# A change to a kernel

A Trainium2 kernel in Tile. Each change is traced through the code before it is run; then its result is given, and at the end why.

## The inputs

From the reference program:

~~~python
D_MODEL = 1024
BATCH = 1
SEQ = 512
DEPTH = 1
PLE_DIM = 256
N_ATT_HEADS = 8
ATT_HEAD_DIM = 64
ATT_WIDTH = N_ATT_HEADS * ATT_HEAD_DIM
KV_RANK = 128
N_IDX_HEADS = 8
IDX_HEAD_DIM = 64
TOPK_MAX = 256
Q_BLOCK = 128
D_CONV = 512
CONV_GROUPS = 8
CONV_K = 3
D_FF = 2816
FFN_CONV_K = 3
N_BRANCHES = 2
LN_EPS = 1e-5
DEEPNORM_ALPHA = (2.0 * DEPTH) ** 0.25
DEEPNORM_BETA = (8.0 * DEPTH) ** -0.25
IN_SPLITS = (ATT_WIDTH, KV_RANK, N_IDX_HEADS * IDX_HEAD_DIM, IDX_HEAD_DIM, N_IDX_HEADS,
             D_CONV, D_CONV, D_CONV, D_MODEL, D_MODEL)
IN_WIDTH = sum(IN_SPLITS)
kernel_name = "hybrid_dsa_shortconv_convffn_deepnorm_ple"
_drawn_inputs = setup_inputs
def setup_inputs(seed: int = 0) -> dict:
    key = jax.random.key(seed)
    ks = iter(jax.random.split(key, 40))
    f32 = jnp.float32
    def nrm(shape, scale):
        return jax.random.normal(next(ks), shape, f32) * scale
    def gain(shape):
        return 1.0 + 0.02 * jax.random.normal(next(ks), shape, f32)
    def bias(shape):
        return 0.02 * jax.random.normal(next(ks), shape, f32)
    L = DEPTH
    beta = DEEPNORM_BETA
    return {
        "x": jax.random.normal(next(ks), (BATCH, SEQ, D_MODEL), f32),
        "p": jax.random.normal(next(ks), (DEPTH, BATCH, SEQ, PLE_DIM), f32),
        "ln_emb_g": gain((D_MODEL,)),
        "ln_emb_b": bias((D_MODEL,)),
        "w_in": nrm((L, D_MODEL, IN_WIDTH), D_MODEL ** -0.5),
        "b_gate": bias((L, N_BRANCHES, D_MODEL)),
        "kv_norm_g": gain((L, KV_RANK)),
        "w_uk": nrm((L, N_ATT_HEADS, KV_RANK, ATT_HEAD_DIM), KV_RANK ** -0.5),
        "w_uv": nrm((L, N_ATT_HEADS, KV_RANK, ATT_HEAD_DIM), KV_RANK ** -0.5 * beta),
        "k_idx_ln_g": gain((L, IDX_HEAD_DIM)),
        "k_idx_ln_b": bias((L, IDX_HEAD_DIM)),
        "mix_conv_w": nrm((L, CONV_K, D_CONV), CONV_K ** -0.5),
        "mix_conv_b": bias((L, D_CONV)),
        "w_br_att": nrm((L, ATT_WIDTH, D_MODEL), ATT_WIDTH ** -0.5 * beta),
        "w_br_conv": nrm((L, D_CONV, D_MODEL), D_CONV ** -0.5 * beta),
        "w_o": nrm((L, D_MODEL, D_MODEL), D_MODEL ** -0.5 * beta),
        "ln1_g": gain((L, D_MODEL)),
        "ln1_b": bias((L, D_MODEL)),
        "w_ffn_up": nrm((L, D_MODEL, 2 * D_FF), D_MODEL ** -0.5),
        "ffn_conv_w": nrm((L, FFN_CONV_K, 2 * D_FF), FFN_CONV_K ** -0.5),
        "ffn_conv_b": bias((L, 2 * D_FF)),
        "w_ffn_down": nrm((L, D_FF, D_MODEL), D_FF ** -0.5 * beta),
        "w_ple_gate": nrm((L, D_MODEL, D_MODEL), D_MODEL ** -0.5),
        "b_ple_gate": bias((L, D_MODEL)),
        "w_ple": nrm((L, PLE_DIM, D_MODEL), PLE_DIM ** -0.5 * beta),
        "ln2_g": gain((L, D_MODEL)),
        "ln2_b": bias((L, D_MODEL)),
    }
def setup_inputs(seed=0):
    import zlib
    import numpy as np
    out = dict(_drawn_inputs(seed))
    spreads = {}
    factors = {'ln_emb_g': 2.675,
     'ln_emb_b': 2.842,
     'b_gate': 8.0,
     'kv_norm_g': 8.0,
     'w_uk': 3.701,
     'w_uv': 2.835,
     'k_idx_ln_g': 8.0,
     'k_idx_ln_b': 8.0,
     'mix_conv_b': 38.811,
     'w_br_att': 2.845,
     'ln1_g': 2.821,
     'ln1_b': 2.809,
     'ffn_conv_b': 7.129,
     'b_ple_gate': 64.0,
     'ln2_g': 7.835,
     'ln2_b': 7.848}
    for name, (base, spread) in spreads.items():
        noise = np.random.default_rng([zlib.crc32(name.encode()), seed]).standard_normal(out[name].shape)
        drawn = base * np.exp(spread * noise) if base else spread * noise
        out[name] = jnp.asarray(drawn.astype(out[name].dtype))
    for name, factor in factors.items():
        out[name] = (out[name] * factor).astype(out[name].dtype)
    return out
~~~

## The kernel

This version passes the check below. Parts that the changes do not touch are left out, as marked.

~~~python
from contextlib import ExitStack
import concourse.bass as bass
import concourse.tile as tile
from concourse import mybir
from concourse._compat import with_exitstack
from concourse.masks import make_identity
F32 = mybir.dt.float32
F32R = mybir.dt.float32r
AF = mybir.ActivationFunctionType
OP = mybir.AluOpType
P = 128
S = 512
D = 1024
NB = S // P
KC = D // P
# ... lines 16 to 29 left out
NV_GATE, NV_MW, NV_MB, NV_FW, NV_FB, NV_EG, NV_EB = 0, 16, 28, 32, 164, 208, 216
NV = 224
class Chunk:
    def __init__(self, k, src, resident=False, lo="v", after=0, cols=1024, lead=None, tile_of=None):
        self.k, self.src, self.resident, self.lo_eng, self.after = k, src, resident, lo, after
        self.cols = slice(*cols) if isinstance(cols, tuple) else slice(0, cols)
        self.lead = k.LEAD if lead is None else lead
        self.tile_of = tile_of
        self.n = k.counter()
        self.need = None
        self.last = -1
    def dma(self):
        if self.tile_of is not None:
            return
        self.raw = self.k.wpool.tile([P, 1024], F32, name=f"wr{self.n}", tag="wr", bufs=self.k.RAW)
        self.k.nc.sync.dma_start(self.raw[:, self.cols], self.src[:, self.cols])
    def split(self):
        k, nc = self.k, self.k.nc
        if self.tile_of is not None:
            self.raw = self.tile_of()
        if self.resident == "halves":
            self.parts = [[k.k2(f"w{x}{self.n}{i}", F32R) for x in "hl"] for i in range(2)]
            for i, (hi, lo) in enumerate(self.parts):
                raw = self.raw[:, 512 * i:512 * i + 512]
                nc.scalar.copy(hi, raw)
                k.low(self.lo_eng, lo, raw, hi)
            return
        if self.resident:
            self.hi = k.k4(f"wh{self.n}", F32R)
            self.lo = k.k4(f"wl{self.n}", F32R)
        else:
            self.hi = k.wpool.tile([P, 1024], F32R, name=f"wh{self.n}", tag="wh", bufs=k.WHL)
            self.lo = k.wpool.tile([P, 1024], F32R, name=f"wl{self.n}", tag="wl", bufs=k.WHL)
        hi, lo, raw = (t[:, self.cols] for t in (self.hi, self.lo, self.raw))
        nc.scalar.copy(hi, raw)
        k.low(self.lo_eng, lo, raw, hi)
    def rows(self, i):
        if self.resident == "halves":
            return self.parts[i]
        return [t[:, 512 * i:512 * i + 512] for t in (self.hi, self.lo)]
class Kern:
    RAW = 4
    WHL = 4
# ... lines 73 to 79 stand in the diff
        self.wpool = ctx.enter_context(tc.tile_pool(name="wpool", bufs=1))
        self.main = ctx.enter_context(tc.tile_pool(name="main", bufs=1))
        self.small = ctx.enter_context(tc.tile_pool(name="small", bufs=1))
        self.psum = ctx.enter_context(tc.tile_pool(name="psum", bufs=1, space=bass.MemoryType.PSUM))
        self.dram = ctx.enter_context(tc.tile_pool(name="dram", bufs=1, space=bass.MemoryType.DRAM))
        ctx.enter_context(tc.manual_schedule())
# ... lines 86 to 88 left out
    def k4(self, name, dt=F32, shape=(P, 1024)):
        return self.main.tile(list(shape), dt, name=name, tag="k4", bufs=self.NK4)
    def new_hT(self, name):
        self.hTt = [self.main.tile([P, 4, 2, S], F32R, name=f"{name}{i}", tag="hT", bufs=2) for i in range(2)]
        self.hT = [self.hTt[c // 4][:, c % 4] for c in range(KC)]
    def put_T(self, b, h, blocks):
        nc = self.nc
        tb = slice(b * P, (b + 1) * P)
        for g in range(2):
            t = self.ps("xT")
# ... lines 99 to 108 left out
    def k2(self, name, dt=F32, shape=(P, 512)):
        return self.main.tile(list(shape), dt, name=name, tag="k2", bufs=8)
    def ps(self, name):
        return self.psum.tile([P, 512], F32, name=f"{name}_{self.counter()}", tag="ps", bufs=8)
    def sm(self, name, shape, dt=F32, bufs=1):
        return self.small.tile(list(shape), dt, name=f"{name}_{self.counter()}", tag=name, bufs=bufs)
    def low(self, eng, lo, raw, hi):
        (self.nc.vector if eng == "v" else self.nc.gpsimd).tensor_tensor(lo, raw, hi.bitcast(F32), op=OP.subtract)
    def evac_split(self, hi, lo, src):
        self.nc.scalar.copy(hi, src)
        self.nc.vector.tensor_tensor(lo, src, hi.bitcast(F32), op=OP.subtract)
# ... lines 120 to 123 left out
        self.nc.gpsimd.tensor_tensor(lo, t, hi.bitcast(F32), op=OP.subtract)
    def mm3(self, out, wh, wl, xh, xl, start, stop):
        t = self.nc.tensor
        t.matmul(out, wh, xh, start=start, stop=False)
        t.matmul(out, wh, xl, start=False, stop=False)
        t.matmul(out, wl, xh, start=False, stop=stop)
    def mm3_pair(self, heads, qs, n):
        for qp, kp in ((0, 0), (0, 1), (1, 0)):
            for o, q, k, half in heads:
                rows = slice(half * 64, half * 64 + 64)
# ... lines 134 to 152 left out
    def ln_aggr(self, st):
# ... lines 154 to 156 left out
        nm = self.sm("nm", [P, 1], bufs=4)
# ... lines 158 to 160 left out
        nc.gpsimd.tensor_tensor(nmr, nm, r, op=OP.mult)
# ... lines 162 to 176 left out
        self.vec = self.sm("vec", [P, NV])
# ... lines 178 to 206 left out
    def start(self):
# ... lines 208 to 232 left out
        def turn(b):
# ... lines 234 to 236 left out
            for c in range(KC):
                at = c % 2 * 256 + b % 2 * P
                nc.tensor.transpose(xT[g][c // 2][:, at:at + P], self.xb[b][:, c * P:(c + 1) * P], self.ident)
        hx = {}
        def affine(g, q):
            t = hx[g, q] = self.k4(f"hx{g}{q}", F32, (P, 4, 256))
            for i in range(4):
                c = 4 * q + i
                src = xT[g][c // 2][:, c % 2 * 256:c % 2 * 256 + 256]
# ... lines 246 to 252 left out
        def low(g, q):
            hi, lo = (self.hTt[q][:, :, i, 256 * g:256 * g + 256] for i in range(2))
            nc.vector.tensor_tensor(lo, hx[g, q], hi.bitcast(F32), op=OP.subtract)
# ... lines 256 to 267 left out
        def wx_split(i, eng):
            raw = self.wx_raw[i // 2][:, i % 2 * 2:i % 2 * 2 + 2]
            nc.scalar.copy(wx[i][:, :, 0], raw)
            eng.tensor_tensor(wx[i][:, :, 1], raw, wx[i][:, :, 0].bitcast(F32), op=OP.subtract)
        def small_proj(b, between=None):
# ... lines 273 to 281 left out
            for c in range(KC):
                nc.tensor.matmul(o[:, :200], self.hT[c][:, 1, tb], w[c][:, :200], start=False, stop=c == KC - 1,
                                 skip_group_check=True)
# ... lines 285 to 396 left out
        for b in range(NB):
            nc.sync.dma_start(self.hdram[b], self.xb[b])
        for i in range(3):
            nc.sync.dma_start(self.pwdram[i], pw[i].rearrange("p b n -> p (b n)"))
        def finish():
            self.ckT = self.k4("ckT", F32R, (P, 2, S))
            self.kiT = self.k4("kiT", F32R, (P, 2, S))
            for b in range(NB):
                small_T(b)
# ... lines 406 to 411 stand in the diff
        for c in range(KC):
            self.mm3(o, w[0][:, c], w[1][:, c], self.hT[c][:, 0, n], self.hT[c][:, 1, n],
                     c == 0, c == KC - 1)
        return o
    def plan(self):
        nc, a = self.nc, self.a
        self.steps = []
        self.chunks = []
        self.preps = {}
        self.own_advance = set()
        self.nd = self.ns = 0
        def chunk(src, **kw):
            c = Chunk(self, src, **kw)
            self.chunks.append(c)
            return c
        def step(fn, ws=()):
            i = len(self.steps)
            for w in ws:
                if w.need is None:
                    w.need = i
                w.last = i
            self.steps.append(fn)
        def wa(i, **kw):
            return chunk(a["w_a"][i], **kw)
# ... lines 436 to 438 left out
            def f():
                o = self.fm(w, LATE, "qi")
                t = self.k4(f"qi{j}", F32R, (P, 2, S - P))
                self.evac_split(t[:, 0], t[:, 1], o)
                self.qiT.append(t)
            return f
        def qatt(j, w):
            def f():
                o = self.fm(w, nm="qa")
                t = self.k4(f"qa{j}", F32R, (P, 2, S))
                self.evac_split_by_pool(f"qac{j}", t[:, 0], t[:, 1], o)
                self.qaT.append(t)
            return f
        self.first_half = []
        def in_halves(fn, w):
            ab = [slice(0, 256), slice(256, S)]
            def first():
# ... lines 456 to 463 left out
        def scores(b, heads):
            SB = (b + 1) * P
# ... lines 466 to 468 left out
            os = self.mm3_pair([(self.ps("raw")[:, :SB], self.qiT[h // 2], self.kiT, h % 2) for h in heads],
# ... lines 470 to 476 left out
        def topk(b):
            SB = (b + 1) * P
# ... lines 479 to 498 left out
        def latent_prep(name):
            def f():
                raw = self.k2(f"{name}_raw")
                nc.scalar.dma_start(raw, a[name])
                w = self.latent_w[name] = self.k4(name, F32R, (P, 2, 512))
                nc.scalar.copy(w[:, 0], raw)
                nc.gpsimd.tensor_tensor(w[:, 1], raw, w[:, 0].bitcast(F32), op=OP.subtract)
# ... lines 506 to 527 left out
        def att_a(g, b):
            SB = (b + 1) * P
            qs = slice(b * P, (b + 1) * P)
            mx = self.sm("mx", [P, 4], bufs=2)
            sums = self.sm("sums", [P, 4], bufs=2)
            pt = [self.k4(f"p{g}_{b}_{i}", F32, (P, 2, S)) for i in range(2)]
            os = []
# ... lines 535 to 552 left out
        def att_b(g, b, pt):
            pv = self.pv.setdefault(g, {})
            for c in range(b + 1):
# ... lines 556 to 563 left out
                at = slice(0, P) if c == b else slice(b % 2 * P, b % 2 * P + P)
# ... lines 565 to 567 left out
                o = self.ps("at")
# ... lines 569 to 584 left out
            def f():
                if n in (5, 9):
                    att_c(n // 9)
                if 0 <= n - 1 < len(seq):
                    g, b = seq[n - 1]
                    att_b(g, b, self.att_state.pop(n - 1))
                if 0 <= n < len(seq):
                    g, b = seq[n]
                    while b not in self.ready:
                        next(self.side)
                    self.att_state[n] = att_a(g, b)
# ... lines 596 to 614 left out
        def cvc(o, j):
            t = self.k2(f"cvc{j}")
            nc.scalar.copy(t, o)
            self.cv["c"] = t
        def cvx(o, j):
            u = self.k2(f"cvu{j}")
            nc.vector.tensor_tensor(u, o, self.cv["c"], op=OP.mult)
            t = self.k2(f"cvt{j}")
            conv_mix(t, u, j)
            self.cv["t"] = t
        def cvb(o, j):
            y = self.k2(f"cvy{j}")
            nc.vector.tensor_tensor(y, o, self.cv["t"], op=OP.mult)
            d = self.k4(f"cvT{j}", F32R, (P, 2, S))
            nc.scalar.copy(d[:, 0], y)
            nc.gpsimd.tensor_tensor(d[:, 1], y, d[:, 0].bitcast(F32), op=OP.subtract)
            self.cvT.append(d)
        fns = dict(c=cvc, x=cvx, b=cvb)
        def conv(kind, j, w):
# ... lines 634 to 658 stand in the diff
                wh, wl = (t.rearrange("p (j k m) -> p j k m", j=2, k=4) for t in (w.hi, w.lo))
                for i in range(2):
                    j = 2 * jj + i
                    s = self.gs[j]
                    o = self.ps("br")
                    for c in range(4):
                        self.mm3(o, wh[:, i, c], wl[:, i, c], src[c][:, 0], src[c][:, 1], c == 0, c == 3)
                    nc.vector.tensor_tensor(s[which], o, s[which], op=OP.mult)
                    if which == 0:
                        nc.vector.tensor_tensor(s[0], s[0], s[1], op=OP.add)
                        d = self.k4(f"mT{j}", F32R, (P, 2, S))
                        nc.scalar.copy(d[:, 0], s[0])
                        nc.gpsimd.tensor_tensor(d[:, 1], s[0], d[:, 0].bitcast(F32), op=OP.subtract)
                        self.mT.append(d)
                        del self.gs[j]
            return f
        def tok_mm(o, w, kk, act, b, start, stop, n=slice(0, 512), check=True):
            tb = slice(b * P, (b + 1) * P)
            wh, wl = (t.rearrange("p (k n) -> p k n", k=2)[:, kk, n] for t in (w.hi, w.lo))
            nc.tensor.matmul(o, act[:, 0, tb], wh, start=start, stop=False, skip_group_check=not check)
            nc.tensor.matmul(o, act[:, 0, tb], wl, start=False, stop=False, skip_group_check=not check)
            nc.tensor.matmul(o, act[:, 1, tb], wh, start=False, stop=stop, skip_group_check=not check)
        def wb(i, **kw):
            return chunk(a["w_b"][i], **kw)
        def and_scores(j, fn):
            def f():
                fn()
                if j < 0:
                    self.small_keys()
                    return
                for b in (3, 2, 1):
                    scores(b, range(2 * j, 2 * j + 2))
# ... lines 691 to 694 left out
        for j in range(4):
            fn = qidx(j, w := wa(j))
            step(and_scores(j - 2, fn) if j else fn, [w])
        for i, (w, kind) in enumerate(early):
            step(and_scores(2 + i, w.second), [w])
            w.need = 0
        def with_att(n, fn):
            i = len(self.steps)
            self.own_advance.add(i)
            def f():
                att_step(n)()
                self.advance(i)
                fn()
            return f
        def and_latent(fn, proj):
            def f():
                fn()
                proj()
# ... lines 713 to 729 stand in the diff
                fn = qatt(o[1], w)
            else:
                w = wa(8 + 3 * o[1] + "cxb".index(o[0]), lo="p" if i else "v")
# ... lines 733 to 742 stand in the diff
            self.hr = []
            ge, be = self.k4("ge"), self.k4("be")
            self.bcast("ln_emb_g", D, ge)
            self.bcast("ln_emb_b", D, be)
            for t in (ge, be):
                nc.scalar.mul(t, t, ALPHA)
            for b in range(NB):
                t = self.k4(f"hr{b}")
                nc.sync.dma_start(t, self.hdram[b])
                self.hr.append(t)
            self.res_affine = ge, be
        def res_affine(b):
            t, (ge, be) = self.hr[b], self.res_affine
            nc.vector.tensor_tensor(t, t, ge, op=OP.mult)
            nc.vector.tensor_tensor(t, t, be, op=OP.add)
        def ln1_load():
# ... lines 759 to 767 stand in the diff
            nc.scalar.copy(self.zps[h, b], self.hr[b][:, 512 * h:512 * h + 512])
        self.preps.setdefault(len(self.steps) - 1, []).append(lambda: [onto(0, b) for b in range(NB)])
        def wo_half0(kk, w):
            def f():
                if kk == 0:
                    ln1_load()
                for i in range(2):
                    for b in range(NB):
                        tok_mm(self.zps[0, b], w, i, self.mT[2 * kk + i], b, False, kk == 3 and i == 1, check=False)
                if kk == 2:
                    onto(1, 0)
                if kk == 3:
                    self.st1 = {}
                    for b in range(NB):
                        self.st1[b] = self.sm("st", [P, 2, 6], bufs=4)
                        nc.vector.bn_stats(self.st1[b][:, 0], self.zps[0, b])
            return f
        def ln1(b):
            z = self.hr[b]
            mv, r, nmr = self.ln_aggr(self.st1[b])
            for h in range(2):
                hs = slice(512 * h, 512 * h + 512)
                nc.vector.scalar_tensor_tensor(z[:, hs], self.zps.pop((h, b)), mv[:, 0:1], self.g1[:, hs],
                                               op0=OP.subtract, op1=OP.mult)
# ... lines 792 to 798 left out
            def f():
                if b < NB - 1:
                    onto(1, b + 1)
                o = self.zps[1, b]
                for kk in range(4):
                    for i in range(2):
                        tok_mm(o, ws[kk], i, self.mT[2 * kk + i], b, False, kk == 3 and i == 1, check=False)
                nc.vector.bn_stats(self.st1[b][:, 1], o)
                ln1(b)
                if b >= 1:
                    ln1_T(b - 1)
# ... lines 810 to 813 left out
        ws = [wb(4 + kk, resident=kk > 1) for kk in range(4)]
        for b in range(NB):
            step(wo_half1(b, ws), ws)
        def ple1(pc, w):
            def f():
                self.pw = [[self.k4(f"pw{h}{i}", F32, (P, 2, 512)) for i in range(2)] for h in range(2)]
                act = [[t.rearrange("p (k t) -> p k t", k=2)[:, k] for t in (pc.hi, pc.lo)] for k in range(2)]
                for b in range(2, NB):
                    tb = slice(b * P, (b + 1) * P)
                    o = self.ps("ple")
                    for k in range(2):
                        wh, wl = (t.rearrange("p (k n) -> p k n", k=2)[:, k] for t in (w.hi, w.lo))
                        self.mm3(o, act[k][0][:, tb], act[k][1][:, tb], wh, wl, k == 0, k == 1)
                    nc.scalar.copy(self.pw[1][b // 2][:, b % 2], o)
            return f
        at_wo = len(self.steps) - 2 * NB
        gate_raw = {}
        def gate_load(u):
            def f():
                gate_raw[u] = [self.k4(f"pgr{u}{i}") for i in range(4)]
                for i, t in enumerate(gate_raw[u]):
                    nc.sync.dma_start(t, a["w_b"][10 + 2 * i + u])
            return f
        def gate_sums(u):
            ra, rb, rc, rd = gate_raw[u]
            return [lambda to=to, x=x, y=y: nc.vector.tensor_tensor(to, x, y, op=OP.add)
                    for to, x, y in ((rd, rc, rd), (rc, ra, rc), (ra, ra, rd), (rb, rb, ra))]
# ... lines 841 to 847 stand in the diff
        at_ple = len(self.steps)
        self.gsum, self.gacc = {}, {}
        def ple_back(i):
            return lambda: nc.sync.dma_start(self.pw[i // 2][i % 2], self.pwdram[i].rearrange("p (b n) -> p b n", b=2))
        for i in range(3):
            self.preps.setdefault(at_ple + 1 + i, []).append(ple_back(i))
        GATE = {"a": ("X", 0, 0), "b": ("Y", 1, 0), "cd": ("Z", None, 0), "acd": ("X", None, 2),
                "abcd": ("Z", 1, 1), "ac": ("X", None, 1), "d": ("X", None, 3)}
        def gate_mm(name, u, w):
            bank, g, n = GATE[name]
            if u == 0 and name in ("a", "b", "cd"):
                self.gacc[bank] = [self.ps("pg") for _ in range(2)]
            for blk, o in enumerate(self.gacc[bank]):
                for i in range(2):
                    c = 2 * u + i
                    wh, wl = w.rows(i)
                    if g is None:
                        xh, xl = (t[:, blk * P:blk * P + P] for t in self.hsum[n][c])
                    else:
                        tb = slice((2 * n + blk) * P, (2 * n + blk) * P + P)
                        xh, xl = (self.hT[4 * g + c][:, k, tb] for k in range(2))
                    first, last = c == 0 and name in ("a", "b", "cd"), c == 3 and name in ("b", "abcd", "d")
# ... lines 870 to 903 left out
            def f():
                if name == "a" and u == 0:
                    self.bpg = self.k4("bpg")
                    self.bcast("b_ple_gate", D, self.bpg)
                gate_mm(name, u, w)
                if name == "a" and u == 0:
                    ln1_T(3)
                    self.row_sums(0)()
                if u == 1:
                    gate_done(name)
# ... lines 914 to 927 left out
        HALF = NF // 2
# ... lines 929 to 948 left out
        def parts(j, g, t):
            i, late = j % HALF, j >= HALF
# ... lines 951 to 953 left out
            first, second = (p["B21"], p["B22"]) if late else (t[:, :256], p["T3"])
# ... lines 955 to 958 left out
        def sums(i, late, p, first, second):
# ... lines 960 to 967 left out
        def last_sums(q):
            n = 4 if q < 2 else HALF - 8
            t1, b22, b21 = (self.part[x][q][:, :n] for x in ("T1", "B22", "B21"))
# ... lines 971 to 975 left out
        def ffn(j, which, w):
            def f():
                o = self.fm(w, nm="ff")
                do_later()
                conv_up(j, which, o)
# ... lines 981 to 983 left out
        EARLY = 15
        wsum = {j: [self.dram.tile([P, 1024], F32, name=f"ws{i}{j}", tag=f"ws{i}{j}") for i in range(2)]
# ... lines 986 to 988 left out
            def f():
                if i == 0:
                    nc.sync.dma_start(wsum[j][0][:, :512], u[:, :512])
                    nc.sync.dma_start(wsum[j][0][:, 512:], g[:, :512])
                else:
                    nc.sync.dma_start(wsum[j][1][:, :512], g[:, 512:])
                    nc.sync.dma_start(wsum[j][1][:, 512:], g[:, :512])
            return f
        def weight_add(j, i):
            u, (s0, s1) = a["w_a"][37 + 2 * j], wsum[j]
# ... lines 999 to 1042 stand in the diff
                    block_mm(z, w, 0, self.hsum[0], True, False)
                    nc.scalar.mul(cu[:, B], z, -1.0)
                    block_mm(x, w, 1, self.hsum[2], False, False)
# ... lines 1046 to 1052 stand in the diff
                    self.later.append(lambda: conv_up(j, 0, cg))
                else:
                    block_mm(x, w, 1, self.hsum[3], False, True)
                    nc.scalar.mul(cu[:, A], x, -1.0)
                    del self.blocks[j]
                    self.later.append(lambda: conv_up(j, 1, cu))
# ... lines 1059 to 1069 left out
        def sum_add(n, i, cols=slice(0, 1024)):
            return lambda: nc.gpsimd.dma_start(sd[n][i][:, cols], adds[n](i)[:, cols], accum_op=OP.add,
                                               max_dma_last_dim=4096)
        at_ff = len(self.steps)
        self.row_sums = row_sums
        for at, f in ((1, row_parts(0)), (2, row_sums(2)), (3, row_parts(2)), (5, row_sums(1)), (6, row_parts(1)),
                      (8, row_sums(3)), (9, row_parts(3))):
            self.preps.setdefault(at_ple + at, []).append(f)
        parts_of = [(0, 0), (0, 1), (1, 1), (1, 0)]
        for f, at in ((gate_bias, (6, 10, 13, None)), (gate_sigmoid, (7, 11, 14, 15)), (gate_mult, (13, 17, 21, 26)),
                      (lambda f, t: gate_add(f, t, 0), (14, 18, 23, 28)), (lambda f, t: gate_add(f, t, 1), (15, 20, 25, 30))):
# ... lines 1081 to 1084 left out
        def last_block():
            for j in left:
                w = wa(37 + 2 * j, cols=(512, 1024))
                step(by_blocks(j, 3, w), [w])
            left.clear()
# ... lines 1090 to 1104 left out
        for n in range(3):
            self.preps.setdefault(len(self.steps), []).append(do_later)
        n_ff = len(self.steps) - at_ff
        for q in range(3):
            self.preps.setdefault(at_ff + n_ff - (4, 2, 0)[q], []).append(lambda q=q: last_sums(q))
        def at_step(at, f, eng=None):
            def g():
                if eng is not None:
                    t = self.sm("token", [P, 1], bufs=6)
                    if eng is nc.vector:
                        nc.vector.memset(t, 0.0)
                    else:
                        nc.scalar.copy(t, self.neghalf)
                    nc.gpsimd.tensor_tensor(self.sm("behind", [P, 1], bufs=2), t, self.neghalf, op=OP.mult)
                f()
            self.preps.setdefault(at, []).append(g)
        pairs = BY_BLOCKS[:EARLY], BY_BLOCKS[EARLY:]
        first, late = copies[:12], copies[12:]
# ... lines 1123 to 1129 stand in the diff
            at = at_ple - 2 + n // 2 if n < 4 else at_ple + 1 + (n - 4) * 4 // 5 if n < 20 else at_ple + 16 + 3 * (n - 20)
            at_step(at, sum_copy(name, i))
        those = [weight_add(j, i) for j in pairs[1] for i in (0, 1, 3, 2)]
        rows_of = [sum_add(name, i, slice(512 * h, 512 * h + 512)) for name, i in first for h in range(2)]
        n = len(those)
        turns = [x for two in zip(those, rows_of) for x in two] + rows_of[n:]
        for n, f in enumerate(turns):
            at_step(at_ff - 2 + 11 * n // 6, f, nc.scalar)
        for n, (name, i) in enumerate(late):
            at_step(at_ff + (n_ff - 6 + n * 5 // 4 if n < 5 else n_ff + 1 + 3 * (n - 5)), sum_add(name, i), nc.scalar)
# ... lines 1140 to 1143 left out
        F0, F1 = slice(0, 512), slice(512, 1024)
        def take_part(name, q):
# ... lines 1146 to 1148 left out
                    t = [self.main.tile([P, 4, 2, S], F32R, name=f"{name}{x}", tag="hT", bufs=2) for x in "hl"]
# ... lines 1150 to 1155 left out
            raw = self.part[name][q]
# ... lines 1157 to 1168 left out
        def product_mm(o, c, n, kk, w, blk):
            name, bank = PRODUCTS[n][1:]
            hi, lo = self.split[name]
            wh, wl = (t.rearrange("p (k n) -> p k n", k=2) for t in (w.hi, w.lo))
            tb = slice(blk * P, blk * P + P)
            for i in range(min(2, HALF - 2 * kk)):
                k = 2 * kk + i
                ah, al = (t[k // 4][:, k % 4, tb] for t in (hi, lo))
                onto = (n, blk, c.start) == (6, 1, 256)
                first, last = k == 0 and n not in (2, 4) and not onto, k == HALF - 1
# ... lines 1179 to 1221 left out
            def f():
                if n == 0 and kk == 0:
                    load_last()
                bank = PRODUCTS[n][2]
                if kk == 0 and n not in (2, 4):
                    self.banks[bank] = [[self.ps("dn")[:, :c[1] - c[0]] for c in cuts(n, blk)] for blk in range(2)]
                for blk in range(2):
                    for o, c in zip(self.banks[bank][blk], cuts(n, blk)[:1]):
                        product_mm(o, slice(*c), n, kk, w, blk)
                if kk == NCH - 1 and n < 5:
                    after_product(n)
                if n == 5 and kk in (1, 3):
                    last_norm(kk // 2)
                if n == 6:
                    finish_late(kk)
# ... lines 1237 to 1241 left out
        def last_norm(b):
            by_pool = b == NB - 2
            z, st = self.h1[b], self.st2[b]
            rows = self.out[b * P:(b + 1) * P, :]
# ... lines 1246 to 1254 left out
            def first():
# ... lines 1256 to 1272 left out
        def tail(blk, ws):
            b = 2 + blk
            def f():
                for at, (o, c) in enumerate(zip(self.banks["V"][blk], cuts(6, blk))):
                    for kk in range(0 if at else NCH - TAILC, NCH):
                        product_mm(o, slice(*c), 6, kk, ws[kk], blk)
                    if at:
                        nc.vector.bn_stats(self.st2[b][:, at], o)
                    else:
                        add_to(b, slice(*c), o)
                        part_stats(b, slice(*c))
                    if self.pending:
                        self.pending.pop()()
                last_norm(b)
            return f
        self.pending = []
        for i, (name, q) in enumerate((p[1], q) for p in PRODUCTS[1:] for q in range(3)):
            self.preps.setdefault(len(self.steps) + 8 * i // 5, []).append(lambda x=name, q=q: take_part(x, q))
        ws = []
        for n, (src, name, bank) in enumerate(PRODUCTS):
            for kk in range(NCH if n < 6 else NCH - TAILC):
                w = chunk(src[kk], resident=n == 6, cols=1024 if kk < NCH - 1 else 512)
                step(product(n, kk, w), [w])
                if n == 6:
                    ws.append(w)
        ws += [chunk(sd["abcd"][kk], resident=kk > 3, cols=1024 if kk < NCH - 1 else 512) for kk in range(NCH - TAILC, NCH)]
        for blk in range(2):
            step(tail(blk, ws), ws if blk else ws[NCH - TAILC:])
        for n, name in ((5, "w_uk"), (8, "w_uv")):
            self.preps.setdefault(n, []).append(latent_prep(name))
        nxt = 10 ** 9
        for c in reversed(self.chunks):
            c.due = max(min(c.need - c.lead, nxt - 1 if c.last > c.need else nxt), c.after)
            nxt = c.due
    def advance(self, i, most=10 ** 9):
        ch = self.chunks
        def load():
            while self.nd < len(ch) and self.nd < self.ns + self.RAW:
                ch[self.nd].dma()
                self.nd += 1
        load()
        while self.ns < min(len(ch), most) and ch[self.ns].due <= i:
            c = ch[self.ns]
            if not c.resident and sum(not x.resident and x.last >= i for x in ch[:self.ns]) >= self.WHL:
                break
            c.split()
            self.ns += 1
            load()
    def run(self):
        for i, fn in enumerate(self.steps):
            if i not in self.own_advance:
                self.advance(i)
            for f in self.preps.get(i, ()):
                f()
            fn()
            if self.side_from is not None and i >= self.side_from:
                left = self.SIDE_NS
                while left > 0:
                    c = next(self.side, None)
# ... lines 1332 to 1338 left out
def _layout(inputs):
# ... lines 1340 to 1342 left out
    at = np.cumsum([0, 512, 128, 512, 64, 8, 512, 512, 512, 1024, 1024])
    q_att, c_kv, q_idx, k_idx, w_idx, cv_b, cv_c, cv_x, g_att, g_conv = (
        w_in[:, at[i]:at[i + 1]] for i in range(10))
    def rows(w):
        return w.reshape(w.shape[0] // P, P, w.shape[1]).transpose(1, 0, 2)
    def col(w, j):
        return rows(w[:, j * P:(j + 1) * P]).reshape(P, -1)
    up = g["w_ffn_up"][0]
    wa = [col(q_idx, j) for j in range(4)] + [col(q_att, j) for j in range(4)]
# ... lines 1352 to 1369 left out
    br = [np.concatenate([col(w, 2 * jj), col(w, 2 * jj + 1)], axis=1)
# ... lines 1371 to 1408 left out
~~~

## The check

Each version is built for the chip and then run in the instruction-level simulator with its race detector on. The run must end, and the outputs must be finite and agree with the reference within bounds. A version can fail by a data race, a semaphore race, a deadlock, NaN or inf, wrong values, a read of memory that it has not written, or a refusal by the build. The simulator fills memory that was never written with NaN and refuses most reads of bytes that still belong to an earlier tile. Tile gives a tile its slot at its first write; tiles of one tag take their slots in the order in which the code first writes them, while other ready work may be reordered; a deadlock over slots is found when the kernel is built.

## Change 1, to the kernel above

~~~diff
--- before.py
+++ after.py
@@ -73,7 +73,7 @@
     LEAD = 3
     NK4 = 28
     SIDE_NS = 3600
-    ATT_AT = (-2, 0, 2, 4, 6, 8, 9, 10, 12, 14)
+    ATT_AT = (12, 14, 15, 17, 18, 19, 20, 21, 23, 24)
     def __init__(self, ctx, tc, a, out):
         self.ctx, self.tc, self.nc, self.a, self.out = ctx, tc, tc.nc, a, out
         self._n = 0
@@ -406,6 +406,7 @@
             self.evac_split(self.kiT[:, 0], self.kiT[:, 1], self.ki_ps)
             self.evac_split(self.ckT[:, 0], self.ckT[:, 1], self.ck_ps)
         self.small_keys = finish
+        self.hblock = {(q, g): t for (g, q), t in hx.items()}
     def fm(self, chunk, n=slice(0, S), nm="fm", o=None):
         o = self.ps(nm)[:, :n.stop - n.start] if o is None else o
         w = [t.rearrange("p (k m) -> p k m", k=KC) for t in (chunk.hi, chunk.lo)]
@@ -634,25 +635,88 @@
             def f():
                 fns[kind](self.fm(w, nm="cv"), j)
             return f
+        self.hsum = {}
+        def row_sums(n):
+            def f():
+                b11, b12, b21, b22 = (self.hblock[g, h] for g in range(2) for h in range(2))
+                t, x, y, minus = ((b11, b11, b12, False), (b12, b22, b12, False),
+                                  (b11, b11, b22, True), (b21, b11, b21, True))[n]
+                if minus:
+                    nc.vector.scalar_tensor_tensor(t, x, -1.0, y, op0=OP.mult, op1=OP.subtract)
+                else:
+                    nc.vector.tensor_tensor(t, x, y, op=OP.subtract)
+            return f
+        def row_parts(n, eng="v"):
+            def f():
+                b = self.hblock[((0, 0), (0, 1), (0, 0), (1, 0))[n]]
+                hi, lo = (self.k4(f"hs{x}{n}", F32R, (P, 4, 256)) for x in "hl")
+                nc.scalar.copy(hi, b)
+                self.low(eng, lo, b, hi)
+                self.hsum[n] = [(hi[:, c], lo[:, c]) for c in range(4)]
+            return f
+        def block_rows(g, h):
+            return [tuple(self.hT[4 * g + c][:, k, 256 * h:256 * h + 256] for k in range(2)) for c in range(4)]
+        def block_mm(o, w, at, rows, start, stop):
+            wh, wl = (t.rearrange("p (k m) -> p k m", k=KC)[:, 4 * at:4 * at + 4] for t in (w.hi, w.lo))
+            for c, (xh, xl) in enumerate(rows):
+                for i, (l, r) in enumerate(((wh, xh), (wh, xl), (wl, xh))):
+                    nc.tensor.matmul(o, l[:, c], r, start=start and c + i == 0, stop=stop and c == 3 and i == 2,
+                                     skip_group_check=True)
         self.mT = []
         self.gs = {}
-        def gate(j, which, w):
-            def f():
-                o = self.fm(w, nm="gt")
-                if which == 0:
-                    self.gs[j] = [None, o]
-                    return
-                pa, pc = self.gs[j][1], o
-                if j < 2:
-                    s = [self.k2(f"sig{j}{i}") for i in range(2)]
+        def pair_chunks(i):
+            def first_sums():
+                t, g, u = self.k4(f"ws{i}"), first.raw, last.raw
+                nc.gpsimd.tensor_tensor(u[:, :512], u[:, :512], u[:, 512:], op=OP.add)
+                nc.gpsimd.tensor_tensor(t[:, 512:], g[:, :512], u[:, 512:], op=OP.add)
+                nc.vector.tensor_tensor(t[:, :512], g[:, :512], u[:, :512], op=OP.add)
+                return t
+            def second_sum():
+                x = first.raw[:, 512:]
+                nc.vector.tensor_tensor(x, x, sums.raw[:, :512], op=OP.add)
+                return x
+            first = wa(i)
+            sums = chunk(None, tile_of=first_sums)
+            last = wa(i + 1)
+            return first, sums, last, chunk(None, tile_of=second_sum, cols=512)
+        def gate_pair(j, n, ws):
+            first, sums, last, third = ws
+            A, B = slice(0, 256), slice(256, 512)
+            bias = [self.vec[:, NV_GATE + 8 * i + j:NV_GATE + 8 * i + j + 1] for i in range(2)]
+            def f():
+                if n == 0:
+                    if j < 2:
+                        out = [self.k2(f"sig{j}{i}") for i in range(2)]
+                    else:
+                        t = self.k4(f"sig{j}", F32, (P, 2, S))
+                        out = [t[:, 0], t[:, 1]]
+                    self.gs[j] = out
+                    self.gblocks[j] = [self.ps("gtb")[:, :256] for _ in range(3)]
+                x, y, z = self.gblocks[j]
+                ga, gc = self.gs[j]
+                if n == 0:
+                    block_mm(x, first, 0, block_rows(0, 0), True, False)
+                    nc.scalar.copy(ga[:, A], x)
+                    block_mm(y, first, 1, block_rows(1, 0), True, True)
+                    nc.vector.tensor_tensor(ga[:, A], ga[:, A], y, op=OP.add)
+                elif n == 1:
+                    block_mm(z, last, 0, self.hsum[0], True, False)
+                    nc.scalar.mul(gc[:, B], z, -1.0)
+                    block_mm(x, sums, 0, self.hsum[2], False, False)
+                    nc.scalar.copy(ga[:, B], x)
+                elif n == 2:
+                    block_mm(z, third, 0, block_rows(1, 1), False, True)
+                    nc.vector.tensor_tensor(ga[:, B], ga[:, B], z, op=OP.add)
+                    block_mm(x, sums, 1, self.hsum[1], False, False)
+                    nc.vector.tensor_tensor(gc[:, B], gc[:, B], x, op=OP.subtract)
+                    nc.scalar.activation(ga, ga, AF.Sigmoid, bias=bias[0])
                 else:
-                    t = self.k4(f"sig{j}", F32, (P, 2, S))
-                    s = [t[:, 0], t[:, 1]]
-                for i, src in ((0, pa), (1, pc)):
-                    col = NV_GATE + 8 * i + j
-                    nc.scalar.activation(s[i], src, AF.Sigmoid, bias=self.vec[:, col:col + 1])
-                self.gs[j] = s
-            return f
+                    block_mm(x, last, 1, self.hsum[3], False, True)
+                    nc.scalar.activation(gc[:, A], x, AF.Sigmoid, bias=bias[1], scale=-1.0)
+                    nc.scalar.activation(gc[:, B], gc[:, B], AF.Sigmoid, bias=bias[1])
+                    del self.gblocks[j]
+            return f
+        self.gblocks = {}
         def branch(jj, which, w):
             src = (self.attT, self.cvT)[which]
             def f():
@@ -713,17 +777,28 @@
             return f
         at_first = len(self.steps)
         order = [("b", 0)] + [("q", j) for j in range(4)] + [(kind, j) for j in range(1, 4) for kind in "cxb"]
-        att_at = {len(order) + at: n for n, at in enumerate(self.ATT_AT)}
-        order += [("g", 0, 0), ("g", 0, 1), ("g", 1, 0), ("g", 1, 1), ("r", 0, 1),
-                  ("g", 2, 0), ("g", 2, 1), ("g", 3, 0), ("g", 3, 1), ("r", 1, 1), ("g", 4, 0), ("g", 4, 1),
-                  ("g", 5, 0), ("g", 5, 1), ("r", 2, 1), ("r", 0, 0), ("r", 1, 0), ("r", 2, 0)]
-        order += [("g", j, i) for j in (6, 7) for i in range(2)] + [("r", 3, 1), ("r", 3, 0)]
+        order += [("G", 0), ("G", 1), ("G", 2), ("r", 0, 1), ("G", 3), ("G", 4), ("G", 5), ("r", 1, 1), ("r", 2, 1),
+                  ("G", 6), ("G", 7), ("r", 3, 1), ("r", 0, 0), ("r", 1, 0), ("r", 2, 0), ("r", 3, 0)]
+        self.at_order, late = [], []
+        def last_block():
+            for j, ws in late:
+                step(gate_pair(j, 3, ws), [ws[2]])
+            late.clear()
         for i, o in enumerate(order):
-            if o[0] == "g":
-                w = wa(20 + 2 * o[1] + o[2], lo="p" if i < 16 else "v")
-                fn = gate(o[1], o[2], w)
-            elif o[0] == "r":
-                w = chunk(a["w_br"][2 * o[1] + o[2]], lo="p" if i < 16 else "v")
+            n = self.ATT_AT.index(i) if i in self.ATT_AT else None
+            self.at_order.append(len(self.steps))
+            if o[0] == "G":
+                j = o[1]
+                ws = pair_chunks(20 + 2 * j)
+                fn = gate_pair(j, 0, ws)
+                step(with_att(n, fn) if n is not None else fn, [ws[0]])
+                last_block()
+                step(gate_pair(j, 1, ws), [ws[1], ws[2]])
+                step(gate_pair(j, 2, ws), [ws[1], ws[3]])
+                late.append((j, ws))
+                continue
+            if o[0] == "r":
+                w = chunk(a["w_br"][2 * o[1] + o[2]])
                 fn = branch(o[1], o[2], w)
             elif o[0] == "q":
                 w = wa(4 + o[1], lo="v" if o[1] == 1 else "p")
@@ -733,10 +808,9 @@
                 fn = conv(*o, w)
             if i in (8, 10):
                 fn = and_latent(fn, kproj if i == 8 else vproj)
-            n = att_at.get(i)
-            if n is not None:
-                fn = with_att(n, fn)
-            step(fn, [w])
+            step(with_att(n, fn) if n is not None else fn, [w])
+            last_block()
+        at_gates, at_last = self.at_order[14], self.at_order[-5]
         self.side_from = at_first - 1
         self.h1 = []
         def res_load():
@@ -759,9 +833,12 @@
             self.g1, self.b1 = self.k4("g1"), self.k4("b1")
             self.bcast("ln1_g", D, self.g1)
             self.bcast("ln1_b", D, self.b1)
-        self.preps.setdefault(at_first + max(att_at) + 2, []).append(res_load)
+        self.preps.setdefault(at_last, []).append(res_load)
         for b in range(NB):
-            self.preps.setdefault(at_first + max(att_at) + 4 + b, []).append(lambda b=b: res_affine(b))
+            self.preps.setdefault(at_last + 2 + b // 2, []).append(lambda b=b: res_affine(b))
+        for at, f in ((1, row_sums(0)), (2, row_parts(0, "p")), (2, row_sums(2)), (3, row_parts(2, "p")), (3, row_sums(1)),
+                      (4, row_parts(1, "p")), (4, row_sums(3)), (5, row_parts(3, "p"))):
+            self.preps.setdefault(at, []).append(f)
         self.zps = {}
         def onto(h, b):
             self.zps[h, b] = self.ps("wo")
@@ -841,7 +918,7 @@
         for u in range(2):
             self.preps.setdefault(at_wo - 5 + 4 * u, []).append(gate_load(u))
             self.preps.setdefault(at_wo + 1 + u, []).append(lambda u=u: [f() for f in gate_sums(u)])
-        self.hblock, self.hsum = {}, {}
+        self.hblock = {}
         first_gate = [wb(10 + u, resident="halves", lead=9) for u in range(2)]
         pc, w = chunk(a["p_T"]), wb(9)
         step(ple1(pc, w), [pc, w])
@@ -999,44 +1076,17 @@
             to, what = ((s0[:, :512], u[:, 512:]), (s0[:, 512:], s0[:, :512]),
                         (s1[:, :512], s0[:, 512:]), (s1[:, 512:], u[:, :512]))[i]
             return lambda: nc.gpsimd.dma_start(to, what, accum_op=OP.add, max_dma_last_dim=4096)
-        def row_sums(n):
-            def f():
-                b11, b12, b21, b22 = (self.hblock[g, h] for g in range(2) for h in range(2))
-                t, x, y, minus = ((b11, b11, b12, False), (b12, b22, b12, False),
-                                  (b11, b11, b22, True), (b21, b11, b21, True))[n]
-                if minus:
-                    nc.vector.scalar_tensor_tensor(t, x, -1.0, y, op0=OP.mult, op1=OP.subtract)
-                else:
-                    nc.vector.tensor_tensor(t, x, y, op=OP.subtract)
-            return f
-        def row_parts(n):
-            def f():
-                b = self.hblock[((0, 0), (0, 1), (0, 0), (1, 0))[n]]
-                hi, lo = (self.k4(f"hs{x}{n}", F32R, (P, 4, 256)) for x in "hl")
-                nc.scalar.copy(hi, b)
-                nc.vector.tensor_tensor(lo, b, hi.bitcast(F32), op=OP.subtract)
-                self.hsum[n] = [(hi[:, c], lo[:, c]) for c in range(4)]
-            return f
-        def block_mm(o, w, at, rows, start, stop):
-            wh, wl = (t.rearrange("p (k m) -> p k m", k=KC)[:, 4 * at:4 * at + 4] for t in (w.hi, w.lo))
-            for c, (xh, xl) in enumerate(rows):
-                for i, (l, r) in enumerate(((wh, xh), (wh, xl), (wl, xh))):
-                    nc.tensor.matmul(o, l[:, c], r, start=start and c + i == 0, stop=stop and c == 3 and i == 2,
-                                     skip_group_check=True)
         self.blocks = {}
         def by_blocks(j, n, w):
-            def rows(g, h):
-                return [(self.hT[4 * g + c][:, 0, 256 * h:256 * h + 256], self.hT[4 * g + c][:, 1, 256 * h:256 * h + 256])
-                        for c in range(4)]
             def f():
                 if n == 0:
                     self.blocks[j] = [self.ps("ffb")[:, :256] for _ in range(3)] + [self.k2(f"c{i}{j}") for i in range(2)]
                 x, y, z, cg, cu = self.blocks[j]
                 A, B = slice(0, 256), slice(256, 512)
                 if n == 0:
-                    block_mm(x, w, 0, rows(0, 0), True, False)
+                    block_mm(x, w, 0, block_rows(0, 0), True, False)
                     nc.scalar.copy(cg[:, A], x)
-                    block_mm(y, w, 1, rows(1, 0), True, True)
+                    block_mm(y, w, 1, block_rows(1, 0), True, True)
                     nc.vector.tensor_tensor(cg[:, A], cg[:, A], y, op=OP.add)
                     do_later()
                 elif n == 1:
@@ -1046,7 +1096,7 @@
                     nc.scalar.copy(cg[:, B], x)
                     do_later()
                 elif n == 2:
-                    block_mm(z, w, 0, rows(1, 1), False, True)
+                    block_mm(z, w, 0, block_rows(1, 1), False, True)
                     nc.vector.tensor_tensor(cg[:, B], cg[:, B], z, op=OP.add)
                     block_mm(x, w, 1, self.hsum[1], False, False)
                     nc.vector.tensor_tensor(cu[:, B], cu[:, B], x, op=OP.subtract)
@@ -1123,7 +1173,7 @@
         for n, (j, i) in enumerate((j, i) for i in range(2) for j in pairs[0]):
             at_step(at_first + 15 * n // (2 * EARLY), weight_copy(j, i))
         for n, (j, i) in enumerate((j, i) for i in (0, 1, 3, 2) for j in pairs[0]):
-            at_step(at_first + 15 + 17 * n // (4 * EARLY), weight_add(j, i), nc.vector)
+            at_step(at_gates + 1 + (at_last - at_gates - 1) * n // (4 * EARLY), weight_add(j, i), nc.vector)
         for n, (j, i) in enumerate((j, i) for j in pairs[1] for i in range(2)):
             at_step(at_wo + 4 + n // 2, weight_copy(j, i))
         for n, (name, i) in enumerate(copies):
~~~

### Trace

1. Hunks in order.
- `ATT_AT` becomes absolute positions in `order`.
- `start` adds `self.hblock` over the four `hx` tiles (tag "k4").
- `row_sums`, `row_parts`, `block_rows` and `block_mm` move up in `plan`. `row_parts` gains an engine argument.
- `gate` becomes `pair_chunks` plus `gate_pair`: seven block products per gate pair, with three "gtb" PSUM banks, "k4" tiles `ws{i}`, and sums made inside "wr" raw tiles.
- `order` and its loop change, with `last_block` delayed by one item.
- `res_load` and `res_affine` move; row sums become preps at steps 1 to 5.
- The reset of `hsum` moves, while `self.hblock = {}` stays. The FFN drops its own helpers.
- `weight_add` gets new steps.

2. Are the block keys right? `hx[g, q]` reads `xT[g]`, with `c = 4 * q + i` and tokens `256 * g`. So g is the token half and q the feature half. `{(q, g): t for (g, q), t in hx.items()}` gives hblock[feature half, token half], the order `row_sums` unpacks. The keys close.

3. Do in-place sums lose data? Write B11, B12, B21, B22.
- Step 1: b11 = B11 - B12.
- Step 2: parts 0 are taken, then b11 = -(B11 - B12) - B22.
- Step 3: parts 2 are taken, then b12 = B22 - B12. B12's earlier reader is done.
- Step 4: parts 1 are taken, then b21 = -b11 - B21 = B11 - B12 + B22 - B21.
- Step 5: parts 3 are taken.

Therefore hsum[0] = B11-B12, hsum[2] = B12-B11-B22, hsum[1] = B22-B12 and hsum[3] = B11-B12+B22-B21. Every part is taken before its tile is overwritten. The GpSimd subtraction touches only SBUF, so the Trainium skill's PSUM page (GpSimd cannot touch PSUM) is respected.

4. Does `self.hblock = {}` in `plan` wipe the map? It does if `plan` runs after `start`. The call order is in left-out lines, so nothing is concluded from it.

5. PSUM accumulation: x starts at `block_mm(x, first, 0, ..., True, False)` and goes on through n = 1, 2, 3. z starts at n = 1 and ends at n = 2; y is alone. Each `self.ps("gtb")` is a whole bank, so no start flag of one group clears another's bits. By the skill's PSUM page, the hardware allows a synchronised read of a partial sum in mid-group, so `nc.scalar.copy(ga[:, B], x)` is legal on the chip.

6. Raw buffers. Let the pair be f (first), f+1 (sums, no DMA), f+2 (last), f+3 (third, no DMA). `sums.split()` runs with ns = f+1. `load()` has issued up to f+4, so `last.raw` exists. The sum instructions write `u` before `last.split()` reads it, which is a traced dependency.

After G5 the chunks are r, r, G6 first. With ns = f+3, `load()` issues f+6, the fifth raw tile counting `first.raw`, while `second_sum` still reads `first.raw` later in code. Is this a cycle? The DMA on the sync queue waits at most for the release of `first.raw`. The release needs a VectorE add, the ScalarE copy and the subtraction, none of which needs the new tile. No cycle is shown in the printed lines. How `manual_schedule` treats such a slot is not printed, so a small risk remains.

7. The weight sums. Let g = [g0, g1] be `first.raw` and u = [u0, u1] be `last.raw`, each half 512 columns = 4 feature chunks. The former `gate` fed both through `fm` against hT 0 to 7, so these are plain halves. Executed in order:
- `u[:, :512]` = u0+u1.
- `t[:, 512:]` = `g[:, :512] + u[:, 512:]` = g0+u1.
- `t[:, :512]` = g0+u0+u1.
- `third` = g1+g0+u0+u1.

`last` splits into [u0+u1, u1].

8. Run the products by hand for one j.
- n = 0: x = g0 B11, y = g1 B21; ga[A] = g0 B11 + g1 B21, correct.
- n = 1: z = (u0+u1)(B11-B12), gc[B] = -z, x = g0 B11 + (g0+u0+u1)(B12-B11-B22), copied to ga[B].
- n = 2: z += (g0+g1+u0+u1)B22. ga[B] = g0 B12 + g1 B22, since the u terms cancel. Correct.
- Then x += W(B22-B12), with W = `sums` half 1. gc[B] = -z_old - x.

Before W: x = g0 B12 - g0 B22 + (u0+u1)(B12-B11-B22). Thus -z_old - x without W is -g0(B12-B22) + (u0+u1)B22. The target u0 B12 + u1 B22 requires -W(B22-B12) = g0(B12-B22) + u0(B12-B22), so W = g0+u0.

9. The code gives W = g0+u1. Could a different order of halves in the left-out layout make up for it? The last product is `block_mm(x, last, 1, self.hsum[3], ...)`, with half 1 of `u` as u1. With W = g0+u0, x = -u0 B11 - u1 B21 and `scale=-1.0` gives the right value. So the last product needs one half and W needs the other; naming them differently cannot satisfy both. The FFN's `weight_add` agrees: `(s1[:, 512:], u[:, :512])` adds half 0 to g0, while its last block reads `cols=(512, 1024)`.

10. Size: gc[B] is off by (u1-u0)(B12-B22), and gc[A], as -x, is off by (u0-u1)(B22-B12). Gate weights have scale D_MODEL^-0.5, and h has spread near 2.7. The pre-activation error is therefore of order several units on the whole convolution gate, in every token and for all eight j. The sigmoid stays finite, but its values move over most of 0 to 1. The later norm does not undo this.

11. Remaining places. `last_block` and `late` are rebound later in `plan`, but the first versions are called before that. `third` has `cols=512` and is used only with at = 0, so its unwritten columns are not read. `at_order[14]` is G 0, since 1+4+9 = 14. Attention at positions 12 to 24 finishes before ("r", 0, 0) at 26; the last entry of `ATT_AT`, 24, is G 7.

12. Weighing: the g0+u1 sum is certain on every schedule and gives finite, wrong gates. The fifth raw tile and the order of `plan` and `start` are only possible build troubles. Wrong values are forecast.

Verdict before the run: it gives wrong values (chance of passing: 4 in 100).

### Result

The version read memory that it had not written, or went out of bounds.

~~~text
RuntimeError: Attempt to read data for sbuf tensor sig7_3495 (id: 573) accessed memory that's potentially conflicting with
  - pT1_0_0_2719 (line 90, id: 448)
~~~

## Trying a fix

The message says a read of `sig7_3495` met bytes still held by the earlier tile `pT1_0_0_2719`: part of sig7 was never written. In `order`, ("G", 7) is followed at once by ("r", 3, 1). The loop adds the branch step first and calls `last_block()` after it. So `branch(3, 1)` reads all of `s[1]` for j = 7 while `gate_pair(7, 3)`, which first writes `gc[:, A]` and finishes `gc[:, B]`, still waits in `late`. No other branch meets a late j of its own pair: G 2 is late at ("r", 0, 1), G 5 at ("r", 1, 1). A repair must flush before such a branch; that leaves the items of `order` alone. The wrong sum of steps 8 and 9 stands behind it: `t[:, 512:]` needs g0+u0, taken before `u[:, :512]` changes.

~~~diff
--- before.py
+++ after.py
@@ -668,6 +668,6 @@
             def first_sums():
                 t, g, u = self.k4(f"ws{i}"), first.raw, last.raw
+                nc.gpsimd.tensor_tensor(t[:, 512:], g[:, :512], u[:, :512], op=OP.add)
                 nc.gpsimd.tensor_tensor(u[:, :512], u[:, :512], u[:, 512:], op=OP.add)
-                nc.gpsimd.tensor_tensor(t[:, 512:], g[:, :512], u[:, 512:], op=OP.add)
                 nc.vector.tensor_tensor(t[:, :512], g[:, :512], u[:, :512], op=OP.add)
                 return t
@@ -809,4 +809,6 @@
             if i in (8, 10):
                 fn = and_latent(fn, kproj if i == 8 else vproj)
+            if o[0] == "r" and any(j // 2 == o[1] for j, _ in late):
+                last_block()
             step(with_att(n, fn) if n is not None else fn, [w])
             last_block()
~~~

Both halves of `gc` are now written before `branch(3, 1)` reads them, and W = g0+u0 makes the gate products cancel to the two plain projections. The step count is unchanged; only two neighbouring steps swap, `res_load` still precedes both, and the "gtb" bank of x and the last chunk are released sooner. No tile is added. What remains is a slot order or a race that the first failure hid; the printed lines show none. Chance of passing: 83 in 100.

The patched version passed the check.

The run confirms that the two edits together pass; neither was tested alone, and the patched version was not run on a chip. The patch cures both faults and gives up only pair 7's one-item delay. "A repair must flush before such a branch" is too strong: an `order` with another item between ("G", 7) and ("r", 3, 1) would also put the last part first. No printed line shows another place to mend.

## Why change 1 failed

The deciding rule, behind the message, is that the columns that a read covers must first be written through the tile that is read: the simulator refuses most reads of bytes that still belong to an earlier tile. Before the change the lines were safe, because the second step of `gate` wrote both sigmoids of a pair whole before any branch step read them. A chip would be harmed too: it would multiply stale bytes in columns A, and the late part would then overwrite the product there.

The second fault's rule is algebra. The seven products share sums, so the weight half that multiplies B22-B12 must cancel the shared terms in the value left in `x`. An operand changed in place must also be read before the change where its old value is wanted.

The trace in hindsight. Step 11 missed the fault. It rightly noted that "`last_block` and `late` are rebound later in `plan`, but the first versions are called before that", but never asked which step reads `gs[j]` before the delayed part. Listing the steps after `("G", 7)` would have shown it: parts 0, 1 and 2, then `branch(3, 1)`, then part 3. Step 8's algebra is right, but it does not ask whether all four parts run before a reader.

Steps 7 to 10 found a real second fault, and the patched version no longer has it. Its wrong values were never seen in a run, since the read error comes first and the try mended both at once. Step 12's forecast of wrong values was false: it ranked this fault first because the earlier read was missed. The build trouble that step 6 left open did not appear: the patched version keeps that raw-tile scheme and passed.

To carry over. When a change delays a part of a producer in an order list, write out the resulting steps and check every consumer that runs before the delayed part for columns that only that part writes.
